# A change to a kernel

A Trainium2 kernel in Tile. Each change is traced through the code before it is run; then its result is given, and at the end why.

## The inputs

From the reference program:

~~~python
D_MODEL = 1024
BATCH = 1
SEQ = 256
DEPTH = 2
GRID_W = 64
CTX_LEN = 256
NORM_EPS = 1e-6
ROPE_THETA = 10000.0
Q_BLOCK = 128
GDN_HEADS = 8
GDN_DK = 64
GDN_DV = 64
GDN_CONV = 5
GDN_CHUNK = 64
GDN_QK_W = GDN_HEADS * GDN_DK
GDN_V_W = GDN_HEADS * GDN_DV
MLA_HEADS = 8
MLA_NOPE = 64
MLA_ROPE = 32
MLA_V = 64
MLA_Q_LORA = 256
MLA_KV_LORA = 128
NA_HEADS = 8
NA_DIM = 64
NA_WIN_H = 8
NA_WIN_W = 16
NA_W = NA_HEADS * NA_DIM
GQA_HEADS = 8
GQA_KV_HEADS = 2
GQA_DIM = 64
D_FF = -(-(8 * D_MODEL) // (3 * 256)) * 256
EVEN_SPLITS = (2 * GDN_QK_W + GDN_V_W, GDN_V_W, 2 * GDN_HEADS, 2 * GDN_HEADS, MLA_Q_LORA, MLA_KV_LORA, MLA_ROPE)
ODD_SPLITS = (NA_W, NA_W, NA_W, GQA_HEADS * GQA_DIM, GQA_KV_HEADS * GQA_DIM, GQA_KV_HEADS * GQA_DIM)
IN_EVEN = sum(EVEN_SPLITS)
IN_ODD = sum(ODD_SPLITS)
MIX_EVEN = GDN_V_W + MLA_HEADS * MLA_V
MIX_ODD = NA_W + GQA_HEADS * GQA_DIM
N_EVEN = (DEPTH + 1) // 2
N_ODD = DEPTH // 2
HEAD_DIM = 64
ATTN_WIDTH = D_MODEL // 2
KV_HEADS = 2
def setup_inputs(seed=0):
    out = dict(first_inputs(seed))
    for name, value in second_inputs(seed + 1).items():
        if name != "x":
            out[name + "_2"] = value
    return out
def setup_inputs(seed=0):
    import zlib
    import numpy as np
    out = dict(_drawn_inputs(seed))
    spreads = {}
    factors = {'mla_q_norm': 4.703,
     'mla_kv_norm': 2.98,
     'na_rpb': 12.351,
     'gqa_q_norm': 4.458,
     'gqa_k_norm': 4.477,
     'conv_ln_b_2': 4.665,
     'gdn_out_norm': 2.921}
    for name, (base, spread) in spreads.items():
        noise = np.random.default_rng([zlib.crc32(name.encode()), seed]).standard_normal(out[name].shape)
        drawn = base * np.exp(spread * noise) if base else spread * noise
        out[name] = jnp.asarray(drawn.astype(out[name].dtype))
    for name, factor in factors.items():
        out[name] = (out[name] * factor).astype(out[name].dtype)
    return out
~~~

## The kernel

This version passes the check below. Parts that the changes do not touch are left out, as marked.

~~~python
import math
from contextlib import ExitStack
import numpy as np
import concourse.bass as bass
import concourse.tile as tile
from concourse import mybir
from concourse._compat import with_exitstack
F32 = mybir.dt.float32
FR = mybir.dt.float32r
BF = mybir.dt.bfloat16
I32 = mybir.dt.int32
AF = mybir.ActivationFunctionType
ALU = mybir.AluOpType
AX = mybir.AxisListType
PSUM = bass.MemoryType.PSUM
DRAM = bass.MemoryType.DRAM
D = 1024
S = 256
EPS = 1e-6
NEG = -1.0e30
def _consts():
    packs = {}
    def put(pack, name, a):
        a = np.asarray(a, np.float32).reshape(128, -1)
        packs.setdefault(pack, []).append((name, a))
# ... lines 26 to 43 left out
    def axial(rot):
        t = np.arange(S)
        n = rot // 4
        inv = (10000.0 ** (-(np.arange(n, dtype=np.float32)) / np.float32(n))).astype(np.float32)
        row = (t // 64).astype(np.float32)
        col = (t % 64).astype(np.float32)
        ang = np.concatenate([row[:, None] * inv, col[:, None] * inv], -1).astype(np.float32)
        cs, sn = np.cos(ang.astype(np.float64)), np.sin(ang.astype(np.float64))
        full = np.concatenate([cs, cs, -sn, sn], -1)
        return full.reshape(2, 128, 2 * rot).transpose(1, 0, 2)
# ... lines 54 to 79 left out
CONST, COFF = _consts()
class Ctx:
    pass
def load_const(K, pack, pool):
    t = sbt(K, [128, CONST[pack].shape[1]], F32, "const_" + pack, 1, pool)
    K.nc.gpsimd.dma_start(t, K.ins["const_" + pack])
    K.cst[pack] = t
def const(K, n):
    pack, a, b = COFF[n]
    return K.cst[pack][:, a:b]
def setup(K, tc, ctx, ins, out):
    K.nc = tc.nc
    K.tc = tc
    K.ins = ins
    K.out = out
    K.n = 0
    K.sb = ctx.enter_context(tc.tile_pool(name="sb", bufs=1))
    K.cur = K.sb
    K.dr = ctx.enter_context(tc.tile_pool(name="dr", bufs=1, space=DRAM))
    K.cst = {}
    K.open = []
    K.np = 2
    K.c = lambda n: const(K, n)
def nm(K, s="t"):
    K.n += 1
    return f"{s}{K.n}"
def sbt(K, shape, dt=F32, tag=None, bufs=1, pool=None):
    return (pool or K.sb).tile(shape, dt, name=nm(K, tag or "u"), tag=tag or nm(K, "one"), bufs=bufs)
def cut(K, shape, dt=F32, tag=None, bufs=1):
    return sbt(K, shape, dt, tag, bufs, K.cur)
class Pool:
    def __init__(self, K, name, side="left"):
        self.K, self.name, self.side = K, name, side
    def __enter__(self):
        K = self.K
        self.cm = K.tc.tile_pool(name=nm(K, self.name), bufs=1, reuse_waits="tile", side=self.side)
        p = self.cm.__enter__()
        self.old = K.cur
        K.cur = p
        return p
    def __exit__(self, *a):
        self.K.cur = self.old
        return self.cm.__exit__(*a)
def opened(K, name, side="left"):
    cm = K.tc.tile_pool(name=nm(K, name), bufs=1, reuse_waits="tile", side=side)
    p = cm.__enter__()
    K.open.append((p, cm))
    return p
def closed(K, p):
    for q, cm in K.open:
        if q is p:
            cm.__exit__(None, None, None)
class On:
    def __init__(self, K, pool):
        self.K, self.pool = K, pool
    def __enter__(self):
        self.old, self.K.cur = self.K.cur, self.pool
    def __exit__(self, *a):
        self.K.cur = self.old
class Banks:
    def __init__(self, K, kinds, alias=()):
        self.K, self.kinds, self.alias = K, kinds, dict(alias)
    def __enter__(self):
        K = self.K
        self.cm = K.tc.tile_pool(name=nm(K, "ps"), bufs=1, space=PSUM, reuse_waits="tile")
        K.ps = self.cm.__enter__()
        K.kinds, K.alias = self.kinds, self.alias
    def __exit__(self, *a):
        return self.cm.__exit__(*a)
def bank(K, kind):
    kind = K.alias.get(kind, kind)
    return K.ps.tile([128, 512], F32, name=nm(K, kind), tag=kind, bufs=K.kinds[kind])
def acc(K):
    return bank(K, "acc")
def aux(K):
    return bank(K, "aux")
KG = 2
class Weights:
    def __init__(self, K, pool, rb, hb, tag=""):
        self.K, self.tag = K, tag
        self.raws, self.parts, self.nr = [], [], 0
        self.pool = pool
        self.turn("V")
        self.add(pool, rb, hb)
    def turn(self, pattern, then=None):
        self.first = pattern if then else ""
        self.rest = then or pattern
        self.nt = 0
    def engine(self):
        n, self.nt = self.nt, self.nt + 1
        c = self.first[n] if n < len(self.first) else self.rest[(n - len(self.first)) % len(self.rest)]
        return self.K.nc.gpsimd if c == "P" else self.K.nc.vector
    def add(self, pool, rb, hb):
        self.raws.append((pool, rb))
        self.parts.append((pool, hb))
        self.order()
    def drop(self):
        self.raws.pop()
        self.parts.pop()
        self.order()
    def order(self):
        def spread(xs):
            at = [((i + 0.5) / n, j) for j, (_, n) in enumerate(xs) for i in range(n)]
            return [xs[j] for _, j in sorted(at)]
        self.ro, self.po = spread(self.raws), spread(self.parts)
    def tiles(self):
        K = self.K
        rp, rn = self.ro[self.nr % len(self.ro)]
        pp, pn = self.po[self.nr % len(self.po)]
        self.nr += 1
        return (sbt(K, [128, KG, 512], F32, "wraw", rn, rp), sbt(K, [128, KG, 512], FR, "whi" + self.tag, pn, pp),
                sbt(K, [128, KG, 512], FR, "wlo" + self.tag, pn, pp))
    def cut(self, raw, hi, lo, eng):
        self.K.nc.scalar.copy(hi, raw)
        (eng or self.engine()).tensor_tensor(lo, raw, hi.bitcast(F32), op=ALU.subtract)
    def load(self, w, kt0, nk, c0, wd, eng=None):
        raw, hi, lo = self.tiles()
        self.K.nc.sync.dma_start(raw[:, :nk, :wd],
                                 w[kt0 * 128:(kt0 + nk) * 128, c0:c0 + wd].rearrange("(k p) n -> p k n", p=128))
        self.cut(raw[:, :nk, :wd], hi[:, :nk, :wd], lo[:, :nk, :wd], eng)
        return hi, lo
    def load2(self, wa, wb, kt0, c0):
        raw, hi, lo = self.tiles()
        for i, w in enumerate((wa, wb)):
            self.K.nc.sync.dma_start(raw[:, :, i * 256:(i + 1) * 256],
                                     w[kt0 * 128:(kt0 + KG) * 128, c0:c0 + 256].rearrange("(k p) n -> p k n", p=128))
        self.cut(raw, hi, lo, None)
        return hi, lo
def split(K, hi, lo, src, hi_eng=None):
    nc = K.nc
    (hi_eng or nc.scalar.copy)(hi, src)
    nc.vector.tensor_tensor(lo, src, hi.bitcast(F32), op=ALU.subtract)
def newton(K, v, post=1.0, tag=""):
# ... lines 213 to 228 left out
def rsqrt(K, ss, scale, eps, post=1.0, tag=""):
    p, n = ss.shape[0], ss.shape[-1]
    v = sbt(K, [128, 1 if n == 1 else 64], F32, "rsv%d" % (n == 1) + tag, 2)[:, :n][:p]
    K.nc.vector.tensor_scalar(v, ss, float(scale), float(eps), op0=ALU.mult, op1=ALU.add)
    return newton(K, v, post, tag)
def rstd2(K, ss, tag=""):
    v = sbt(K, [128, 1], F32, "rsv1" + tag, 2)
    K.nc.vector.tensor_scalar(v, ss[:, 0:1], ss[:, 1:2], D * EPS, op0=ALU.add, op1=ALU.add)
    return newton(K, v, math.sqrt(D), tag)
def mod_begin(K):
# ... lines 239 to 251 left out
    K.grow = [[K.dr.tile([2, D], F32, name=f"grow{l}{i}") for i in range(2)] for l in range(2)]
    K.modc = [sbt(K, [128, 2, 48]) for l in range(2)]
def mod_chunk(K, W, pool, l, n, both=False, rows=1):
    nc = K.nc
    ps = bank(K, "gv")
    row = sbt(K, [5, 512], F32, "mrow", rows, pool)
    nc.gpsimd.dma_start(row[4:5, :], K.ins["b_mod"][l, n * 512:(n + 1) * 512].unsqueeze(0))
    for g in range(0, 8, KG):
        hi, lo = W.load(K.ins["w_mod"][l], g, KG, n * 512, 512, nc.gpsimd if both and g % 4 else None)
        for k in range(KG):
            kt = g + k
            nc.tensor.matmul(ps[:4, :], K.cl[:, kt, :], hi[:, k, :], start=(kt == 0), stop=False)
            nc.tensor.matmul(ps[:4, :], K.cl[:, kt, :], lo[:, k, :], start=False, stop=(kt == 7))
    nc.scalar.copy(row[:4, :], ps[:4, :])
    sec, half = divmod(n, 2)
    sel = K.c("sel")[:5, :]
    ps = bank(K, "gv")
    if sec in (2, 5):
        i = sec // 3
        g = sbt(K, [2, 512], F32, "mgr", 1, pool)
        nc.gpsimd.dma_start(g, K.ins["g_post"][l, i, half * 512:half * 512 + 512].partition_broadcast(2))
        nc.tensor.matmul(ps[:2, :], sel, row, start=True, stop=True)
        nc.vector.tensor_tensor(g, ps[:2, :], g, op=ALU.mult)
        nc.gpsimd.dma_start(K.grow[l][i][:, half * 512:half * 512 + 512], g)
        return
    for f in range(4):
        nc.tensor.matmul(ps[:, 2 * f:2 * f + 2], row[:, f * 128:(f + 1) * 128], sel, start=True, stop=True)
    f0 = sec * 8 + half * 4
    dst = K.modc[l][:, :, f0:f0 + 4]
    src = ps[:, :8].rearrange("p (f s) -> p s f", s=2)
    if sec in (1, 4):
        gain = K.col("pre")[:, (l * 2 + sec // 3) * 8 + half * 4:(l * 2 + sec // 3) * 8 + half * 4 + 4]
        nc.vector.scalar_tensor_tensor(dst, src, 1.0, bc(gain, [128, 2, 4], 1), op0=ALU.add, op1=ALU.mult)
    else:
        nc.vector.tensor_copy(dst, src)
def gate_row(K, l, s, i):
    t = cut(K, [128, D])
    K.nc.gpsimd.dma_start(t, K.grow[l][i][s].partition_broadcast(128))
    return t
def coef_mod(K, l, i, s):
    m = K.modc[l]
    sh, sc = 24 * i, 24 * i + 8
    return lambda k: (m[:, s, sc + k:sc + k + 1], m[:, s, sh + k:sh + k + 1])
def rstd_of(K, h, junk, scale=1.0 / D, eps=EPS):
    nc = K.nc
    ss = sbt(K, [128, 1], F32, "ss", 8)
    nc.scalar.activation(junk, h, AF.Square, accum_out=ss)
    return rsqrt(K, ss, scale, eps)
# ... lines 300 to 314 left out
def norm_tile(K, h, ss, coef, hi, lo, t, row=None):
    r = rstd2(K, ss, "n")
    x = cut(K, [128, D], F32, "xn", 2)
    for q in range(2):
        cs = slice(q * 512, q * 512 + 512)
        if row is not None:
            K.nc.vector.scalar_tensor_tensor(x[:, cs], h[:, cs], r, row[:, cs], op0=ALU.mult, op1=ALU.mult)
        else:
            K.nc.vector.tensor_scalar_mul(x[:, cs], h[:, cs], r)
    to_features(K, x, coef, hi, lo, t)
def squares(K, h, ss, q, tag="yj"):
    j = cut(K, [128, 512], F32, tag, 1)
    K.nc.scalar.activation(j, h[:, q * 512:q * 512 + 512], AF.Square, accum_out=ss[:, q:q + 1])
def post_norm(K, G, hdst, after, sq=True, T=2):
# ... lines 329 to 350 left out
def mm3(K, ps, ah, al, bh, bl, start, stop):
    mm = K.nc.tensor.matmul
    mm(ps, ah, bh, start=start, stop=False)
    mm(ps, ah, bl, start=False, stop=False)
    mm(ps, al, bh, start=False, stop=stop)
def kts(xh, xl, n=None):
    return [(xh[:, k, :], xl[:, k, :]) for k in range(n or xh.shape[1])]
def by_chunk(nc_, T):
    return [(c, t) for c in range(nc_) for t in range(T)]
def by_tile(nc_, T):
    return [(c, t) for t in range(T) for c in range(nc_)]
def linear_tok(K, W, xs, w, chunks, order, consume, kord=None):
    KT = len(xs)
# ... lines 364 to 380 left out
def linear_feat(K, W, xh, xl, w, KT, c0, fts, T, consume, order=None):
# ... lines 382 to 393 left out
def linear_deep(K, W, src, w, KT, lags, consume):
    G = range(0, KT, KG)
# ... lines 396 to 419 left out
def feat_split(K, hi, lo, ps, scale=1.0):
    if scale == 1.0:
        return split(K, hi, lo, ps)
    K.nc.scalar.mul(hi, ps, float(scale))
    K.nc.vector.scalar_tensor_tensor(lo, ps, float(scale), hi.bitcast(F32), op0=ALU.mult, op1=ALU.subtract)
def heads_T(K, src, hi, lo, T, scale=1.0, ps=None):
    ps = aux(K) if ps is None else ps
    for t in range(T):
        K.nc.tensor.transpose(ps[:, t * 128:(t + 1) * 128], src(t), K.ident)
    feat_split(K, hi, lo, ps[:, :T * 128], scale)
def attend(K, pair, t, score, v, O, kinds=("s", "s", "tp", "tp")):
# ... lines 431 to 461 left out
def out_features(K, O, hi, lo, k0, t):
    n = O.shape[-1] // 128
    ps = aux(K)
    for k in range(n):
        K.nc.tensor.transpose(ps[:, k * 128:(k + 1) * 128], O[:, k * 128:(k + 1) * 128], K.ident)
    tk = slice(t * 128, (t + 1) * 128)
    split(K, hi[:, k0:k0 + n, tk], lo[:, k0:k0 + n, tk], ps[:, :n * 128].rearrange("p (k t) -> p k t", k=n))
def bc(ap, shape, axis):
    return ap.unsqueeze(axis).to_broadcast(shape)
def l0_inproj_small(K, W):
    ws = [W.load(K.ins["w_in_even"], g, KG, 2048, 448) for g in range(0, 8, KG)]
    pss = [bank(K, k) for k in ("g", "g", "g", "po")]
    for kt in range(8):
        wh, wl = ws[kt // KG]
        for t in range(4):
            tk = slice(t * 128, (t + 1) * 128)
            mm3(K, pss[t][:, :448], K.uh[:, kt, tk], K.ul[:, kt, tk], wh[:, kt % KG, :448], wl[:, kt % KG, :448],
                kt == 0, kt == 7)
    for t in range(4):
        K.nc.scalar.copy(K.small[:, t, :], pss[t][:, :448])
def l0_first_norm(K, mods):
    nc = K.nc
    X = cut(K, [128, 4, D], F32)
# ... lines 485 to 511 left out
def l0_mla(K, O):
# ... lines 513 to 552 left out
    WK, WQ = Weights(K, K.cur, 1, 1, "k"), Weights(K, K.cur, 1, 1, "q")
# ... lines 554 to 583 left out
            def score(h, t, ps):
                q1, q2, k1, k2 = heads[h]
                tk = slice(t * 128, (t + 1) * 128)
                mm3(K, ps[:, :n], q1[:, tk], q2[:, tk], k1[:, :n], k2[:, :n], True, True)
                return ps[:, :n], None
# ... lines 589 to 613 left out
def gdn_gate(K, W):
    nc = K.nc
    def consume(ci, t, ps):
        g = cut(K, [128, 512], F32, "cvs", 2)
        e = cut(K, [128, 8, 64], F32, "cvo", 2)
        ef = e.rearrange("p h v -> p (h v)")
        nc.scalar.mul(g, ps, 0.5)
        nc.scalar.activation(ef, g, AF.Tanh)
        nc.vector.scalar_tensor_tensor(ef, ef, 1.0, g, op0=ALU.add, op1=ALU.mult)
        nc.gpsimd.tensor_tensor(e, e, bc(K.row("out_norm"), [128, 8, 64], 1), op=ALU.mult)
        nc.gpsimd.dma_start(K.gated[t], ef)
    linear_tok(K, W, kts(K.uh, K.ul), K.ins["w_in_even"], [(1536, 512)], [(0, t) for t in range(4)], consume)
def gdn_norm(K, i):
    nc = K.nc
    ss = cut(K, [128, 32], F32, "nss", 1)
    x = K.qkv[i]
    for t in range(4):
        sq = cut(K, [128, 512], F32, "gsq", 1)
        nc.scalar.activation(sq, x[:, t, :], AF.Square)
        nc.vector.tensor_reduce(ss[:, t * 8:(t + 1) * 8], sq.rearrange("p (h d) -> p h d", h=8), axis=AX.X, op=ALU.add)
    r = rsqrt(K, ss, 1.0, EPS, 1.0 if i else 0.125)
    for t in (1, 0, 3, 2):
        xv = x[:, t, :].rearrange("p (h d) -> p h d", h=8)
        (nc.vector if t % 2 else nc.gpsimd).tensor_tensor(xv, xv, bc(r[:, t * 8:(t + 1) * 8], [128, 8, 64], 2), op=ALU.mult)
# ... lines 638 to 661 left out
    K.g, K.beta = g, beta
    K.eg, K.ekd, K.glc = [], [], []
# ... lines 664 to 683 left out
def gdn_decay(K, t, d, bufs):
    nc = K.nc
    sx = "fb"[d]
    R = cut(K, [128, 8, 64], F32, "gR", 2)
# ... lines 688 to 691 left out
    nc.tensor.matmul(ps, K.identb, bc(K.negb[d], [128, 8, 64], 1), start=False, stop=True)
    E = cut(K, [128, 8, 64], F32, "gE", bufs)
# ... lines 694 to 696 left out
def gdn_matrices(K, second):
    nc = K.nc
    E = {}
# ... lines 700 to 730 left out
def gdn_invert(K, X, tmps):
    nc = K.nc
    L = cut(K, [128, 2, 1024], F32, "gL")
    X = X.rearrange("p (d x) c -> p d (x c)", d=2)
    l0 = cut(K, [128, 1024], F32, "b4", 2)
    nc.gpsimd.memset(X, 0.0)
    for d in range(2):
        nc.gpsimd.memset(X[:, d, 0:1024:33], 1.0)
        scr = K.dr.tile([4, 32, 32, 32], F32, name=f"scr{d}")
# ... lines 740 to 755 left out
    for d in (1, 0):
        P = K.P[d]
        scr = K.dr.tile([4, 32, 32, 32], F32, name=f"scx{d}")
# ... lines 759 to 764 left out
        XT = cut(K, [128, 4, 8, 32], F32, "b4", 2)
        Y = cut(K, [128, 4, 8, 32], F32, "b4", 2)
# ... lines 767 to 797 left out
def gdn_operands(K, d, t):
    nc = K.nc
    q, k, v = K.qkv
    P = K.P[d]
# ... lines 802 to 806 left out
    nc.vector.tensor_tensor(ke, tv(k), sc(K.eg[d]), op=ALU.mult)
    nc.vector.tensor_tensor(qe, tv(q), sc(K.eg[d]), op=ALU.mult)
# ... lines 809 to 826 left out
    Q = cut(K, [128, 8, 64], F32, "gQ", 2)
    nc.sync.dma_start(Q, K.Qd[d, t].rearrange("p (h c) -> p h c", h=8))
    return u, wq, kd, Q
def gdn_o(K, t, a, o, ps):
    if (t, a) in K.owritten:
        K.nc.vector.tensor_tensor(K.O[o, t, :], K.O[o, t, :], ps[o], op=ALU.add)
    else:
        K.owritten.add((t, a))
        K.nc.scalar.copy(K.O[o, t, :], ps[o])
# ... lines 836 to 866 left out
def gdn_run(K):
    K.owritten = set()
    for i in range(4):
        for d in range(2):
            t = i if d == 0 else (1, 0, 3, 2)[i]
            ops = gdn_operands(K, d, t)
            for a in ((0, 1) if d == 0 else (1, 0)):
                gdn_state(K, d, i == 0 and a == d, t, a, *ops, K.S[d])
def gdn_post(K):
    nc = K.nc
    for s in range(2):
        ss = cut(K, [128, 16], F32, "goss", 2)
        gts = []
        for t in (2 * s, 2 * s + 1):
            gt = cut(K, [128, 512], F32, "ggt", 2)
            nc.gpsimd.dma_start(gt[:64], K.gated[t][64:])
            nc.gpsimd.dma_start(gt[64:], K.gated[t][:64])
            gts.append(gt)
            sq = cut(K, [128, 512], F32, "gosq", 1)
            nc.scalar.activation(sq, K.O[:, t, :], AF.Square)
            nc.vector.tensor_reduce(ss[:, t % 2 * 8:t % 2 * 8 + 8], sq.rearrange("p (h d) -> p h d", h=8), axis=AX.X,
                                    op=ALU.add)
        r = rsqrt(K, ss, 1.0 / 64, EPS)
        for t in (2 * s, 2 * s + 1):
            ov = K.O[:, t, :].rearrange("p (h d) -> p h d", h=8)
            nc.vector.tensor_tensor(ov, ov, bc(r[:, t % 2 * 8:t % 2 * 8 + 8], [128, 8, 64], 2), op=ALU.mult)
            nc.gpsimd.tensor_tensor(K.O[:, t, :], K.O[:, t, :], gts[t % 2], op=ALU.mult)
def gdn_out(K, gh, gl):
    for t in range(4):
        tp = aux(K)
        for p in range(4):
            K.nc.tensor.transpose(tp[:, p * 128:(p + 1) * 128], K.O[:, t, p * 128:(p + 1) * 128], K.c("swap"))
        tk = slice(t * 128, (t + 1) * 128)
        split(K, gh[:, :, tk], gl[:, :, tk], tp.rearrange("p (q t) -> p q t", q=4))
def ffn_feat(K, W, l, T, hT, between):
    nc = K.nc
    wg, wu = K.ins["w_ffn_gate"][l], K.ins["w_ffn_up"][l]
    for f0 in range(0, 22, 2):
        ps4 = [acc(K) for _ in range(4)]
        def mms(cs, g, wh, wl, js):
            for j in js:
                fs = slice(j % 2 * 256 + j // 2 * 128, j % 2 * 256 + j // 2 * 128 + 128)
                for k in range(KG):
                    mm3(K, ps4[j][:, cs], wh[:, k, fs], wl[:, k, fs], K.uh[:, g + k, cs], K.ul[:, g + k, cs],
                        g + k == 0, g + k == 7)
        if f0 == 0:
            ws = [(g, *W.load2(wg, wu, g, f0 * 128)) for g in range(0, 8, KG)]
            for cs in (slice(0, T // 2), slice(T // 2, T)):
                for j in range(4):
                    for w in ws:
                        mms(cs, *w, [j])
        else:
            for g in range(0, 8, KG):
                mms(slice(0, T), g, *W.load2(wg, wu, g, f0 * 128), range(4))
        for f in range(2):
            s = cut(K, [128, 512], F32, "sg", 2)
            nc.scalar.activation(s[:, :T], ps4[2 * f][:, :T], AF.Silu)
            nc.vector.tensor_tensor(hT[:, f0 + f, :T], ps4[2 * f + 1][:, :T], s[:, :T], op=ALU.mult)
        between(f0 // 2)
def ffn_tok(K, W, T, xs, ws, nf, act, mh, ml):
# ... lines 927 to 931 left out
            def mms(t, g, wh, wl):
                tk = slice(t * 128, (t + 1) * 128)
                for k in range(KG):
                    mm3(K, pt[t][:, :wd], xs[g + k][0][:, tk], xs[g + k][1][:, tk], wh[:, k, :wd], wl[:, k, :wd],
                        g + k == 0, g + k == 7)
# ... lines 937 to 952 left out
def per_head_norm(K, x, H, g):
    nc = K.nc
    sq = cut(K, [128, 8, 64], F32, "phs", 1)
    ss = cut(K, [128, 8], F32, "phn", 2)
    nc.scalar.activation(sq[:, :H], x, AF.Square)
    nc.vector.tensor_reduce(ss[:, :H], sq[:, :H], axis=AX.X, op=ALU.add)
    r = rsqrt(K, ss[:, :H], 1.0 / 64, EPS)
    nc.vector.tensor_tensor(x, x, bc(r, [128, H, 64], 2), op=ALU.mult)
    nc.gpsimd.tensor_tensor(x, x, bc(g, [128, H, 64], 1), op=ALU.mult)
def rope_tok(K, x, H, n, cc, ns, eng, tag):
    hf = n // 2
    a = cut(K, [128, H, n], F32, tag + "a", 1)
    b = cut(K, [128, H, n], F32, tag + "b", 1)
    eng.tensor_tensor(a, x[:, :, :n], bc(cc, [128, H, n], 1), op=ALU.mult)
    eng.tensor_tensor(b[:, :, :hf], x[:, :, hf:n], bc(ns[:, :hf], [128, H, hf], 1), op=ALU.mult)
    eng.tensor_tensor(b[:, :, hf:], x[:, :, :hf], bc(ns[:, hf:], [128, H, hf], 1), op=ALU.mult)
    eng.tensor_tensor(x[:, :, :n], a, b, op=ALU.add)
def pairs_T(K, x, n, hi, lo, tk, scale=1.0):
    ps = aux(K)
    for p in range(n):
        K.nc.tensor.transpose(ps[:, p * 128:(p + 1) * 128], x[:, p * 128:(p + 1) * 128], K.ident)
    feat_split(K, hi[:, :n, tk], lo[:, :n, tk], ps[:, :n * 128].rearrange("p (q t) -> p q t", q=n), scale)
def score_of(K, qh, ql, kh, kl, n, r, tk, ps):
    mm3(K, ps[:, :n], qh[r, tk], ql[r, tk], kh[r, :n], kl[r, :n], True, True)
    return ps[:, :n]
def l1_mixer(K, W, oh, ol):
# ... lines 979 to 987 left out
    def tok(t):
        return slice(t * 128, (t + 1) * 128)
# ... lines 990 to 1016 left out
    O = [cut(K, [128, 1024]) for _ in range(2)]
    def na(t):
        for pair in range(4):
            def score(h, t, ps):
                b = cut(K, [128, 256], F32, "nab", 4)
                nc.gpsimd.dma_start(b, K.ins["rpbx"][h, t * 128:(t + 1) * 128, :])
                r = slice((h % 2) * 64, (h % 2) * 64 + 64)
                ps = score_of(K, qh[:, pair], ql[:, pair], kh[:, pair], kl[:, pair], 512, r, tok(t), ps)
                nc.vector.tensor_tensor(ps[:, 256:], ps[:, 256:], b, op=ALU.add)
                return ps, None
            attend(K, pair, t, score, lambda h, j: vn[:, j, h * 64:h * 64 + 64], O[t][:, pair * 128:(pair + 1) * 128])
    def gqa(t):
        for pair in range(4):
            g = pair // 2
            def score(h, t, ps):
                r = slice((h % 2) * 64, (h % 2) * 64 + 64)
                return score_of(K, gqh[:, pair], gql[:, pair], gkh[:, g], gkl[:, g], 512, r, tok(t), ps), None
            attend(K, pair, t, score, lambda h, j: vg[:, j, g * 64:g * 64 + 64],
                   O[t][:, 512 + pair * 128:640 + pair * 128])
    linear_tok(K, W, xs, w, chunks, [(c, t) for c in (1, 2) for t in range(4)] + [(0, 2), (0, 3)],
               consume)
    na(0)
    linear_tok(K, W, xs, w, chunks, [(4, t) for t in range(4)] + [(3, 2), (3, 3)], consume)
    na(1)
    for n in range(9, 10):
        mod_chunk(K, W, K.cur, 1, n, True)
    for t in range(2):
        gqa(t)
# ... lines 1045 to 1055 left out
    K.rc, K.rs = cut(K, [128, 2, 16]), cut(K, [128, 2, 16])
# ... lines 1057 to 1078 left out
def s_conv(K, i, oh, ol):
# ... lines 1080 to 1094 left out
    def pool(c, ps):
        u = up[:, c, :]
        nc.scalar.copy(u[:, 16:], ps[:, :256])
        s = [cut(K, [128, 272], F32, "pls", 2) for _ in range(2)]
        cur, step = u, 1
        for lev in range(2 if c == 0 else 4):
            nxt = s[lev % 2]
            last = lev == (1 if c == 0 else 3)
            r = slice(64, 128) if last else slice(0, 128)
            lo = 2 * step - 1
            nc.gpsimd.tensor_tensor(nxt[r, lo:], cur[r, lo:], cur[r, lo - step:272 - step], op=ALU.add)
            prev, cur, step = cur, nxt, 2 * step
        x = px[:, c, :]
        ic = K.c("invcnt").rearrange("p (c t) -> p c t", c=2)[:, c, :]
        nc.gpsimd.tensor_tensor(x[:64], prev[:64, 16:], ic[:64], op=ALU.mult)
        nc.gpsimd.tensor_tensor(x[64:], cur[64:, 16:], ic[64:], op=ALU.mult)
        nc.gpsimd.tensor_tensor(x, x, u[:, 16:], op=ALU.subtract)
    def pool_out(c):
        po = aux(K)
        for q in range(2):
            r = slice(q * 64, q * 64 + 64)
            nc.tensor.matmul(po[r, :256], gw[r, c, :], px[r, c, :], start=True, stop=True)
        y = cut(K, [128, 256], F32, "ply", 1)
        nc.vector.tensor_scalar_mul(y, po[:, :256], psc[:, i, c:c + 1])
        split(K, oh[:, 6 + c, :], ol[:, 6 + c, :], y)
    def conv(c):
        o = cv[:, c, :]
        if c == 1:
            nc.gpsimd.tensor_scalar(o, yp[:, c, 0:256], dw[:, i, c, 0:1], dwb[:, i, c:c + 1], op0=ALU.mult, op1=ALU.add)
            for j in range(1, 31):
                m = cut(K, [128, 256], F32, "cvm", 2)
                nc.gpsimd.tensor_scalar(m, yp[:, c, j:j + 256], dw[:, i, c, j:j + 1], None, op0=ALU.mult)
                nc.gpsimd.tensor_tensor(o, o, m, op=ALU.add)
            return
        nc.vector.tensor_scalar(o, yp[:, c, 0:256], dw[:, i, c, 0:1], dwb[:, i, c:c + 1], op0=ALU.mult, op1=ALU.add)
        for j in range(1, 31):
            nc.vector.scalar_tensor_tensor(o, yp[:, c, j:j + 256], dw[:, i, c, j:j + 1], o, op0=ALU.mult, op1=ALU.add)
# ... lines 1132 to 1158 left out
    def consume(f, ps):
        if f < 2:
            nc.scalar.mul(a[:, f, :], ps[:, :256], 0.5)
        elif f < 4:
            th = cut(K, [128, 256], F32, "cth", 2)
            nc.scalar.activation(th, ps[:, :256], AF.Tanh, scale=0.5)
            nc.vector.scalar_tensor_tensor(yp[:, f - 2, 30:], th, 1.0, a[:, f - 2, :], op0=ALU.add, op1=ALU.mult)
        else:
            pool(f - 4, ps)
# ... lines 1168 to 1204 left out
def s_topk(K, t, idx, mask):
    nc = K.nc
    n = 128 * (t + 1)
    ca = K.c("causal").rearrange("p (t s) -> p t s", t=2)[:, t, :n]
    wk = idx[t][:, :n]
    nc.vector.tensor_tensor(wk, wk, ca, op=ALU.add)
    m8 = cut(K, [128, 8], F32, "m8", 2)
    for _ in range(8):
        nc.vector.max(m8, wk)
        nc.vector.match_replace(wk, m8, wk, -3.0e38)
    nc.vector.tensor_scalar(wk, wk, -2.0e38, NEG, op0=ALU.is_gt, op1=ALU.mult)
    nc.vector.tensor_tensor(mask[:, :n], wk, ca, op=ALU.add)
def s_attend(K, g, t, qh, ql, kh, kl, mask, U, O):
    nc = K.nc
    n = 128 * (t + 1)
    tk = slice(t * 128, t * 128 + 128)
    v = U[:, :, 640 + g * 64:704 + g * 64]
    Og = O[:, g * 256:g * 256 + 256].rearrange("p (x h d) -> p h x d", x=2, h=2)
    for hh in range(2):
        r = slice(hh * 64, hh * 64 + 64)
        ps = bank(K, "s")
        for x in range(2):
            cs = slice(x * n, x * n + n)
            nc.tensor.matmul(ps[:, cs], K.identb, mask[:, :n], start=True, stop=False)
            mm3(K, ps[:, cs], qh[r, 2 * g + x, tk], ql[r, 2 * g + x, tk], kh[r, g, :n], kl[r, g, :n], False, True)
        nmx, sm = cut(K, [128, 2], F32, "anx", 4), cut(K, [128, 2], F32, "asm", 4)
        nc.vector.tensor_reduce(nmx, ps[:, :2 * n].rearrange("p (x s) -> p x s", x=2), axis=AX.X, op=ALU.max, negate=True)
        p, pt = cut(K, [128, 512], F32, "p", 3), cut(K, [128, 512], F32, "pt", 3)
        tp = bank(K, "tp")
        for x in range(2):
            cs = slice(x * n, x * n + n)
            nc.scalar.activation(p[:, cs], ps[:, cs], AF.Exp, bias=nmx[:, x:x + 1], accum_out=sm[:, x:x + 1])
        for j in range(2 * (t + 1)):
            nc.tensor.transpose(tp[:, j * 128:(j + 1) * 128], p[:, j * 128:(j + 1) * 128], K.ident)
        (nc.vector.tensor_copy if hh else nc.scalar.copy)(pt[:, :2 * n], tp[:, :2 * n])
        po = bank(K, "po")
        for x in range(2):
            for j in range(t + 1):
                nc.tensor.matmul(po[:, x * 64:x * 64 + 64], pt[:, x * n + j * 128:x * n + j * 128 + 128], v[:, j, :],
                                 start=(j == 0), stop=(j == t))
        rs = cut(K, [128, 2], F32, "rs", 4)
        nc.vector.reciprocal(rs, sm)
        nc.vector.tensor_tensor(Og[:, hh], po[:, :128].rearrange("p (x d) -> p x d", x=2), bc(rs, [128, 2, 64], 2),
                                op=ALU.mult)
def s_mixer(K, W, i, xh, xl, oh, ol):
    nc = K.nc
    w = K.ins["w_in_2"][i]
    U = cut(K, [128, 2, 1872])
    idx = [cut(K, [128, 256]) for _ in range(2)]
    mask = [cut(K, [128, 256], BF) for _ in range(2)]
    chunks = [(1360, 512), (848, 512), (336, 512), (0, 336)]
    def consume(ci, t, ps):
        c0, wd = chunks[ci]
        nc.scalar.copy(U[:, t, c0:c0 + wd], ps[:, :wd])
    xs = kts(xh, xl)
    cons, conv, pool_out, finish = s_conv(K, i, oh, ol)
    linear_feat(K, W, xh, xl, w, 8, 1872, list(range(4)), 256, cons, [1, 3, 0, 2])
    linear_tok(K, W, xs, w, chunks, by_chunk(4, 2), consume)
    kh, kl = cut(K, [128, 2, 256], FR), cut(K, [128, 2, 256], FR)
    qh, ql = cut(K, [128, 4, 256], FR), cut(K, [128, 4, 256], FR)
    kds = []
    for t in range(2):
        x = U[:, t, 0:640].rearrange("p (h d) -> p h d", d=64)
        rope_tok(K, x, 10, 16, K.rc[:, t, :], K.rs[:, t, :], nc.vector, "rq")
        kds.append(cut(K, [128, 2, 2, 64], F32, "akd", 2))
        nc.vector.tensor_copy(kds[t], bc(U[:, t, 512:640].rearrange("p (h d) -> p h d", d=64), [128, 2, 2, 64], 2))
    with Pool(K, "ix"):
        s_index(K, U, idx, mask)
    for t, kd in enumerate(kds):
        tk = slice(t * 128, t * 128 + 128)
        pairs_T(K, kd.rearrange("p g x d -> p (g x d)"), 2, kh, kl, tk)
        pairs_T(K, U[:, t, 0:512], 4, qh, ql, tk, 0.125)
    linear_feat(K, W, xh, xl, w, 8, 1872, [4, 5], 256, cons)
    conv(1)
    conv(0)
    finish()
    with Pool(K, "at"):
        O = [cut(K, [128, 512]) for _ in range(2)]
        def att(t):
            for g in range(2):
                s_attend(K, g, t, qh, ql, kh, kl, mask[t], U, O[t])
            out_features(K, O[t], oh, ol, 0, t)
        att(0)
        for c in range(2):
            pool_out(c)
        att(1)
def ple_product(K, W, i, pp):
    nc = K.nc
    ph, pl = cut(K, [128, 2, 256], FR), cut(K, [128, 2, 256], FR)
    pt = cut(K, [128, 2, 256])
    nc.gpsimd.dma_start(pt, K.ins["p_2"][i, 0].rearrange("(t p) f -> p t f", p=128))
    for t in range(2):
        pairs_T(K, pt[:, t, :], 2, ph, pl, slice(t * 128, t * 128 + 128))
    def consume(c, t, ps):
        nc.scalar.copy(pp[:, t, c * 512:c * 512 + 512], ps)
    return lambda: linear_tok(K, W, kts(ph, pl), K.ins["ple_proj_2"][i], [(0, 512), (512, 512)], by_chunk(2, 2), consume)
def ple(K, W, i, xh, xl, pp, h, after=None, out=None):
    nc = K.nc
    sss = {}
    def consume(c, t, ps):
        cs = slice(c * 512, c * 512 + 512)
        e = cut(K, [128, 512], F32, "ple", 2)
        nc.scalar.activation(e, ps, AF.Tanh, scale=0.5)
        nc.vector.scalar_tensor_tensor(e, e, 1.0, pp[:, t, cs], op0=ALU.add, op1=ALU.mult)
        nc.vector.scalar_tensor_tensor(h[t][:, cs], e, 0.5, h[t][:, cs], op0=ALU.mult, op1=ALU.add)
        if out is not None:
            nc.sync.dma_start(out[0, t * 128:(t + 1) * 128, cs], h[t][:, cs])
        else:
            if t not in sss:
                sss[t] = cut(K, [128, 2], F32, "yss", 4)
            squares(K, h[t], sss[t], c)
            if c == 1:
                return lambda: after(t, sss[t])
    linear_tok(K, W, kts(xh, xl), K.ins["ple_gate_2"][i], [(0, 512), (512, 512)], by_chunk(2, 2), consume)
@with_exitstack
def body(ctx, tc, ins, out, dbg=None, stop=None):
    K = Ctx()
    setup(K, tc, ctx, ins, out)
    K.dbg = (lambda n, ap: dbg(K, n, ap)) if dbg else (lambda n, ap: None)
    nc = K.nc
    mod_begin(K)
    cols = sbt(K, [128, ins["cols"].shape[1]])
    nc.scalar.dma_start(cols, ins["cols"])
    K.col = lambda n: cols[:, _COLS[n][0]:_COLS[n][1]]
    load_const(K, "id", K.sb)
    K.ident = K.c("ident")
    rows = sbt(K, [128, ins["rows"].shape[1]])
    nc.gpsimd.dma_start(rows, ins["rows"][0].partition_broadcast(128))
    K.row = lambda n: rows[:, _ROWS[n][0]:_ROWS[n][1]]
    K.Qd = {(d, t): K.dr.tile([128, 512], F32, name=f"Qd{d}{t}") for d in range(2) for t in range(4)}
    K.gated = [K.dr.tile([128, 512], F32, name=f"gated{t}") for t in range(4)]
    h = layer0(K)
    layer1(K, h)
    for t in range(2):
        K.dbg(f"h1_{t}", h[t])
    second(K, h)
def l0_mixer(K, W, Om):
    nc = K.nc
    with Pool(K, "c0") as c0:
        K.ones = cut(K, [128, 64])
        nc.gpsimd.memset(K.ones, 1.0)
        K.S = [cut(K, [128, 4, 128]) for _ in range(2)]
        with Pool(K, "qkv"):
            K.small = cut(K, [128, 4, 448])
            K.qkv = [cut(K, [128, 4, 512]) for _ in range(3)]
            with Pool(K, "pq") as pP:
                K.P = [cut(K, [128, 4, 8, 64]) for _ in range(2)]
                pX = opened(K, "X", "right")
                K.uh, K.ul = sbt(K, [128, 8, 512], FR, pool=pX), sbt(K, [128, 8, 512], FR, pool=pX)
                W.add(pX, 1, 2)
                with Pool(K, "n0", "right") as p0:
                    W.add(p0, 4, 1)
                    W.turn("V")
                    def mods():
                        for n in range(4):
                            mod_chunk(K, W, K.cur, 0, n, rows=3)
                        load_const(K, "gdn", pX)
                        load_const(K, "l0", c0)
                    l0_first_norm(K, mods)
                    W.drop()
                    W.turn("V")
                K.identb = sbt(K, [128, 128], BF, pool=pX)
                nc.gpsimd.tensor_copy(K.identb, K.ident)
                K.negb = []
                for n in ("neg_f", "neg_b"):
                    t = sbt(K, [128, 64], BF, pool=pX)
                    nc.gpsimd.tensor_copy(t, K.c(n))
                    K.negb.append(t)
                with Pool(K, "gin", "right") as pg:
                    K.xcs = []
                    for i in range(2):
                        x = cut(K, [128, 2, 260])
                        nc.gpsimd.memset(x[:, :, 0:2], 0.0)
                        nc.gpsimd.memset(x[:, :, 258:260], 0.0)
                        K.xcs.append(x)
                    l0_inproj_small(K, W)
                    with On(K, pP):
                        gdn_gates(K)
                    with Pool(K, "gq") as pq:
                        with On(K, pg):
                            gdn_conv(K, W, 4, 4, True)
                        with Pool(K, "g1"):
                            gdn_norm(K, 1)
                            gdn_matrices(K, False)
                        with On(K, pg):
                            gdn_conv(K, W, 0, 4, True)
                        gdn_norm(K, 0)
                        gdn_matrices(K, True)
                        with Pool(K, "g2"):
                            gdn_invert(K, Om, K.S)
                        with On(K, pg):
                            W.turn("P")
                            gdn_conv(K, W, 8, 4, False)
                            gdn_gate(K, W)
                            W.turn("V")
                W.drop()
                closed(K, pX)
                K.po = opened(K, "o", "right")
                K.O = sbt(K, [128, 4, 512], pool=K.po)
                with Pool(K, "g3"):
                    for d in range(2):
                        nc.gpsimd.memset(K.S[d], 0.0)
                    gdn_run(K)
                    gdn_post(K)
                    with Pool(K, "mla", "right"):
                        l0_mla(K, Om)
                        for n in range(4, 12):
                            mod_chunk(K, W, K.po, 0, n, True)
def layer0(K):
    nc = K.nc
    ins = K.ins
    K.W = W = Weights(K, opened(K, "w", "right"), 2, 2)
    pmo = opened(K, "mo", "right")
    Om = sbt(K, [128, 4, 512], pool=pmo)
    with Banks(K, {"g": 3, "s": 2, "tp": 1, "po": 1, "gv": 1}, {"acc": "s", "aux": "g"}):
        l0_mixer(K, W, Om)
    K.ph = opened(K, "h")
    h = [sbt(K, [128, D], pool=K.ph) for _ in range(2)]
    K.px5 = opened(K, "x5")
    K.uh, K.ul = sbt(K, [128, 8, 512], FR, pool=K.px5), sbt(K, [128, 8, 512], FR, pool=K.px5)
    K.phc = opened(K, "hc")
    hc = [sbt(K, [128, D], pool=K.phc) for _ in range(2)]
    hh = hc + h
    for nme, hs in (("ctx", hc), ("x", h)):
        for t in range(2):
            nc.gpsimd.dma_start(hs[t], ins[nme][0, t * 128:(t + 1) * 128, :])
    st = lambda t: 1 if t < 2 else 0
    with Banks(K, {"acc": 5, "aux": 2, "gv": 1}):
        with Pool(K, "tmp"):
            mh, ml = cut(K, [128, 8, 512], FR), cut(K, [128, 8, 512], FR)
            gdn_out(K, mh[:, 0:4], ml[:, 0:4])
            for t in range(4):
                out_features(K, Om[:, t, :], mh, ml, 4, t)
            K.dbg("gh", mh[:, 0:4])
            K.dbg("mh", mh[:, 4:8])
            closed(K, K.po)
            closed(K, pmo)
            K.px = opened(K, "w", "right")
            W.add(K.px, 1, 2)
            G = [gate_row(K, 0, s, 0) for s in range(2)]
            linear_tok(K, W, kts(mh, ml), ins["w_out_even"], [(0, 512), (512, 512)], by_chunk(2, 4),
                       post_norm(K, lambda t: G[st(t)], lambda t: hh[t],
                                 lambda t, ss: norm_tile(K, hh[t], ss, coef_mod(K, 0, 1, st(t)), K.uh, K.ul, t), T=4),
                       )
            for t in range(4):
                K.dbg(f"hm0_{t}", hh[t])
        with Pool(K, "ff"):
            hT = cut(K, [128, 22, 512])
            W.turn("PPPP", "V")
            with Pool(K, "sg"):
                ffn_feat(K, W, 0, 512, hT, lambda i: mod_chunk(K, W, K.cur, 1, i) if i < 8 else None)
            with Pool(K, "ffd"):
                G = [gate_row(K, 0, s, 1) for s in range(2)]
                def src(g, nk):
                    xh, xl = cut(K, [128, KG, 512], FR, "dxh", 3), cut(K, [128, KG, 512], FR, "dxl", 3)
                    split(K, xh[:, :nk], xl[:, :nk], hT[:, g:g + nk, :])
                    return xh, xl
                linear_deep(K, W, src, ins["w_ffn_down"][0], 22, [0, 1, 1, 2],
                            post_norm(K, lambda t: G[st(t)], lambda t: hh[t],
                                      lambda t, ss: norm_tile(K, hh[t], ss, coef_mod(K, 1, 0, st(t)), K.uh, K.ul, t), T=4))
                for n in range(8, 9):
                    mod_chunk(K, W, K.cur, 1, n, True)
        for t in range(4):
            K.dbg(f"h0_{t}", hh[t])
    closed(K, K.phc)
    closed(K, K.px)
    W.drop()
    return h
def silu_mul(K):
    def act(m, pg, pu):
        K.nc.scalar.activation(m, pg, AF.Silu)
        K.nc.vector.tensor_tensor(m, pu, m, op=ALU.mult)
    return act
def relu_square(K):
    def act(m, p):
        K.nc.scalar.activation(m, p, AF.Relu)
        K.nc.vector.tensor_tensor(m, m, m, op=ALU.mult)
    return act
def mix_banks(K):
    return Banks(K, {"acc": 2, "aux": 1, "s": 2, "tp": 2, "po": 1}, {"gv": "aux"})
def ffn_banks(K):
    return Banks(K, {"acc": 5, "aux": 3}, {"gv": "aux"})
def layer1(K, h):
    nc = K.nc
    ins = K.ins
    W = K.W
    K.px = opened(K, "w", "right")
    W.add(K.px, 1, 2)
    with Pool(K, "l1o"):
        load_const(K, "rest", K.cur)
        oh, ol = cut(K, [128, 8, 256], FR), cut(K, [128, 8, 256], FR)
        W.turn("PPPPPP", "V")
        with mix_banks(K), Pool(K, "l1"):
            l1_mixer(K, W, oh, ol)
        bk = ffn_banks(K)
        bk.__enter__()
        K.dbg("oh", oh)
        closed(K, K.px)
        W.drop()
        pa = opened(K, "a", "right")
        K.uh, K.ul = sbt(K, [128, 8, 256], FR, pool=pa), sbt(K, [128, 8, 256], FR, pool=pa)
        K.pa = pa
        K.px = opened(K, "w", "right")
        W.add(K.px, 2, 6)
        with Pool(K, "tmp"):
            G = gate_row(K, 1, 0, 0)
            linear_tok(K, W, kts(oh, ol), ins["w_out_odd"][0], [(0, 512), (512, 512)], by_tile(2, 2),
                       post_norm(K, lambda t: G, lambda t: h[t],
                                 lambda t, ss: norm_tile(K, h[t], ss, coef_mod(K, 1, 1, 0), K.uh, K.ul, t)))
            for n in range(10, 12):
                mod_chunk(K, W, K.cur, 1, n, True)
    closed(K, K.px5)
    K.ppp = opened(K, "pp")
    K.pp = sbt(K, [128, 2, D], pool=K.ppp)
    for t in range(2):
        K.dbg(f"hm1_{t}", h[t])
    with Pool(K, "ff"):
        mh, ml = cut(K, [128, 22, 256], FR), cut(K, [128, 22, 256], FR)
        W.turn("PPPPPPPP", "VVP")
        with Pool(K, "sg"):
            ffn_tok(K, W, 2, kts(K.uh, K.ul), (ins["w_ffn_gate"][1], ins["w_ffn_up"][1]), 2816,
                    silu_mul(K), mh, ml)
        with Pool(K, "tmp"):
            G = gate_row(K, 1, 0, 1)
            R = row_tile(K, ins["norm_mix_pre_2"][0])
            product = ple_product(K, W, 0, K.pp)
            rope2_tables(K, K.ppp)
            linear_deep(K, W, lambda g, nk: (mh[:, g:g + nk], ml[:, g:g + nk]), ins["w_ffn_down"][1], 22, [0, 5],
                        post_norm(K, lambda t: G, lambda t: h[t],
                                  lambda t, ss: norm_tile(K, h[t], ss, None, K.uh, K.ul, t, R)))
            W.turn("P")
            product()
    bk.__exit__(None, None, None)
def row_tile(K, ap):
    t = cut(K, [128, D])
    K.nc.gpsimd.dma_start(t, ap.partition_broadcast(128))
    return t
def second(K, h):
    nc = K.nc
    ins = K.ins
    W = K.W
    xh, xl = K.uh, K.ul
    ctx = ExitStack()
    p2 = ctx.enter_context(Pool(K, "s"))
    load_const(K, "rest", p2)
    K.identb = cut(K, [128, 128], BF)
    nc.gpsimd.tensor_copy(K.identb, K.ident)
    pp = K.pp
    for i in range(2):
        with Pool(K, "so"):
            oh, ol = cut(K, [128, 8, 256], FR), cut(K, [128, 8, 256], FR)
            closed(K, K.px)
            W.drop()
            K.px = opened(K, "w", "right")
            W.add(K.px, 1, 2)
            W.turn("PPPP", "V")
            with mix_banks(K), Pool(K, "sU"):
                s_mixer(K, W, i, xh, xl, oh, ol)
            closed(K, K.px)
            W.drop()
            K.px = opened(K, "w", "right")
            W.add(K.px, 2, 6)
            bk = ffn_banks(K)
            bk.__enter__()
            K.dbg(f"so{i}", oh)
            with Pool(K, "tmp"):
                G = row_tile(K, ins["norm_mix_post_2"][i])
                R = row_tile(K, ins["norm_mlp_pre_2"][i])
                linear_tok(K, W, kts(oh, ol), ins["w_out_2"][i], [(0, 512), (512, 512)], by_tile(2, 2),
                           post_norm(K, lambda t: G, lambda t: h[t],
                                     lambda t, ss: norm_tile(K, h[t], ss, None, xh, xl, t, R)),
                           [4, 5, 6, 7, 0, 1, 2, 3])
        for t in range(2):
            K.dbg(f"shm{i}_{t}", h[t])
        with Pool(K, "ff"):
            mh, ml = cut(K, [128, 32, 256], FR), cut(K, [128, 32, 256], FR)
            W.turn("PPPPPPPP", "VVP")
            with Pool(K, "sg"):
                ffn_tok(K, W, 2, kts(xh, xl), (ins["w_up_2"][i],), 4096, relu_square(K), mh, ml)
            with Pool(K, "tmp"):
                G = row_tile(K, ins["norm_mlp_post_2"][i])
                linear_deep(K, W, lambda g, nk: (mh[:, g:g + nk], ml[:, g:g + nk]), ins["w_down_2"][i], 32, [0, 5],
                            post_norm(K, lambda t: G, lambda t: h[t],
                                      lambda t, ss: to_features(K, h[t], None, xh, xl, t), sq=False))
        for t in range(2):
            K.dbg(f"shf{i}_{t}", h[t])
        with Pool(K, "tmp"):
            if i == 0:
                R = row_tile(K, ins["norm_mix_pre_2"][1])
                product = ple_product(K, W, 1, pp)
                ple(K, W, i, xh, xl, pp, h,
                    lambda t, ss: norm_tile(K, h[t], ss, None, xh, xl, t, R))
                W.turn("P")
                product()
            else:
                ple(K, W, i, xh, xl, pp, h, out=K.out)
        bk.__exit__(None, None, None)
        for t in range(2):
            K.dbg(f"s{i}_{t}", h[t])
    ctx.close()
    closed(K, K.px)
    closed(K, K.pa)
    closed(K, K.W.pool)
    closed(K, K.ppp)
    closed(K, K.ph)
_DIRECT = ["x", "ctx", "w_mod", "b_mod", "w_ffn_gate", "w_ffn_up", "w_ffn_down", "w_in_odd", "w_out_odd",
           "p_2", "positions_2", "w_in_2", "conv_pw_2", "pool_w_2", "w_out_2", "w_up_2", "w_down_2",
           "ple_proj_2", "ple_gate_2", "norm_mix_post_2", "norm_mlp_post_2", "norm_mix_pre_2", "norm_mlp_pre_2"]
_SQUEEZE = ["w_in_even", "w_out_even"]
def _cols(v):
    v = np.asarray(v)
    return np.moveaxis(v.reshape(v.shape[:-1] + (-1, 128)), -1, 0)
def _na_index():
    q = np.arange(S)
    qr, qc = q[:, None] // 64, q[:, None] % 64
    kr, kc = q[None, :] // 64, q[None, :] % 64
    start = np.clip(qc - 8, 0, 64 - 16)
    inside = (kc >= start) & (kc < start + 16)
    at = (kr - qr + 7) * 31 + (kc - qc + 15)
    return np.where(inside, at, 15 * 31)
def _arrays(i):
    i = {k: np.asarray(v) for k, v in i.items()}
    a = {}
    for n in _DIRECT:
        a[n] = i[n]
    for n in _SQUEEZE:
        a[n] = i[n][0]
    for n, v in CONST.items():
        a["const_" + n] = v
    a["ccols"] = np.stack([_cols(i["c"][0]), _cols(i["c_ctx"])], -1)
    a["g_post"] = np.stack([i["g_post_mix"], i["g_post_ffn"]], 1)
    wq = i["mla_w_q_up"][0].reshape(256, 8, 96)
    a["w_q"] = np.concatenate([wq, wq[:, :, 80:96], wq[:, :, 64:80]], -1).reshape(256, 1024)
    wkv = i["mla_w_kv_up"][0].reshape(128, 8, 2, 64)
    a["w_kv"] = wkv.transpose(2, 0, 1, 3).reshape(256, 512)
    cols = {
        "mla_qn": _cols(i["mla_q_norm"][0]), "mla_kvn": _cols(i["mla_kv_norm"][0]),
        "conv": np.moveaxis(_cols(i["gdn_conv"][0]), 1, 2),
        "pre": _cols(np.stack([i["g_pre_mix"], i["g_pre_ffn"]], 1)),
        "dw": np.moveaxis(_cols(i["conv_dw_2"]), 2, 3), "dwb": _cols(i["conv_b_2"]),
        "lng": _cols(i["conv_ln_g_2"]), "lnb": _cols(i["conv_ln_b_2"]), "psc": _cols(i["pool_scale_2"]),
    }
    a["cols"] = np.concatenate([v.reshape(128, -1) for v in cols.values()], 1)
    a["rows"] = np.concatenate([i[n].reshape(-1) for n in
                                ("gdn_a_log", "gdn_dt_bias", "gdn_out_norm", "gqa_q_norm", "gqa_k_norm")])[None]
    rpb = np.concatenate([i["na_rpb"][0].reshape(8, -1), np.full((8, 1), NEG, np.float32)], 1)
    a["rpbx"] = np.take(rpb, _na_index(), axis=1)
    out = {}
    for n, v in a.items():
        v = np.ascontiguousarray(v)
        out[n] = v.astype(np.int64) if v.dtype.kind in "iu" else v
    return out
_ROWS = {"a_log": (0, 16), "dt_bias": (16, 32), "out_norm": (32, 96), "gqa_qn": (96, 160), "gqa_kn": (160, 224)}
_COLS = {}
# ... lines 1659 to 1663 left out
def kernel(**inputs):
# ... lines 1665 to 1668 left out
    for name, a in _arrays(inputs).items():
        arrays[f"in_{name}_dram"] = a
        ins[name] = nc.dram_tensor(f"in_{name}_dram", a.shape, mybir.dt.from_np(a.dtype), kind="ExternalInput").ap()
    out = nc.dram_tensor("out_0_dram", (1, S, D), F32, kind="ExternalOutput").ap()
# ... lines 1673 to 1677 left out
~~~

## The check

Each version is built for the chip and then run in the instruction-level simulator with its race detector on. The run must end, and the outputs must be finite and agree with the reference within bounds. A version can fail by a data race, a semaphore race, a deadlock, NaN or inf, wrong values, a read of memory that it has not written, or a refusal by the build. The simulator fills memory that was never written with NaN and refuses most reads of bytes that still belong to an earlier tile. Tile gives a tile its slot at its first write; tiles of one tag take their slots in the order in which the code first writes them, while other ready work may be reordered; a deadlock over slots is found when the kernel is built.

## Change 1, to the kernel above

~~~diff
--- before.py
+++ after.py
@@ -1408,7 +1408,7 @@
                     gdn_post(K)
                     with Pool(K, "mla", "right"):
                         l0_mla(K, Om)
-                        for n in range(4, 12):
+                        for n in range(4, 10):
                             mod_chunk(K, W, K.po, 0, n, True)
 def layer0(K):
     nc = K.nc
@@ -1452,7 +1452,7 @@
             hT = cut(K, [128, 22, 512])
             W.turn("PPPP", "V")
             with Pool(K, "sg"):
-                ffn_feat(K, W, 0, 512, hT, lambda i: mod_chunk(K, W, K.cur, 1, i) if i < 8 else None)
+                ffn_feat(K, W, 0, 512, hT, lambda i: mod_chunk(K, W, K.cur, i < 8, i if i < 8 else i + 2) if i < 10 else None)
             with Pool(K, "ffd"):
                 G = [gate_row(K, 0, s, 1) for s in range(2)]
                 def src(g, nk):
~~~

### Trace

1. Hunks.
- Hunk 1: `range(4, 12)` becomes `range(4, 10)` in the "mla" block. Layer 0 chunks 10 and 11 no longer run there, which removes 8 `W.load` calls, two uses each of tags "mrow" and "mgr" in K.po, four "gv" bank uses and the writes of `K.grow[0][1]`.
- Hunk 2: the `between` callback of `ffn_feat` now calls `mod_chunk(K, W, K.cur, i < 8, i if i < 8 else i + 2)` for i < 10. It touches pool "sg", the single "gv" bank of `{"acc": 5, "aux": 2, "gv": 1}`, the W slots, and the layer index, now a bool.

2. Which chunks run? `for f0 in range(0, 22, 2)` gives `f0 // 2` = 0..10.
- Trip 0: l=True, n=0. Trip 7: l=True, n=7.
- Trip 8: l=False, n=10. Trip 9: l=False, n=11. Trip 10: None.
- Layer 0 now runs 0..3 in `mods`, 4..9 in "mla", then 10 and 11; each of 0..11 once. Layer 1 still runs 0..7 here and 8 in "ffd". Nothing is lost or repeated.

3. What do n=10 and 11 write, and who reads it? `divmod(10, 2)` = (5, 0) and `divmod(11, 2)` = (5, 1), so `sec in (2, 5)` holds and i = 5 // 3 = 1. `nc.gpsimd.dma_start(K.grow[l][i][:, half * 512:half * 512 + 512], g)` fills both halves of `K.grow[0][1]`.
- The printed reader is `gate_row(K, 0, s, 1)` in "ffd", after `ffn_feat` returns, so both halves are written earlier in program order.
- The other gate, `gate_row(K, 0, s, 0)`, reads `K.grow[0][0]`, written by n=4, 5 and still in "mla".
- `coef_mod(K, 0, 1, ...)` reads columns 24..39 of `K.modc[0]`, written by sec 3 and 4 (n=6..9), also still in "mla".

4. Is the now close DRAM write and read ordered? The Trainium skill's DMA page says two DMAs on one queue are not ordered for completion; the reader must wait on the writer's semaphore. `K.grow` entries are tiles of the DRAM pool `K.dr`, written and read through Tile, which tracks read-after-write by tile access history and emits that wait. The two half writes overlap the full-row read, so both are predecessors.

5. Can a bool serve as index? `K.grow[l]` and `K.modc[l]` are Python lists, where True is 1 and False is 0. `(l * 2 + sec // 3) * 8` is integer arithmetic: for l=True, n=2, (2 + 0) * 8 = 16, the old value. `K.ins["b_mod"][l, ...]` and `K.ins["w_mod"][l]` index an access pattern; a Python bool is an int and satisfies an integer test or an index conversion. The code of that indexing is not printed, so a small doubt about a refusal remains, with no line supporting one.

6. Does "sg" grow? "mrow" is `[5, 512]` with one slot and already used by trips 0..7. "mgr" is `[2, 512]` with one slot and used by n=4, 5 of layer 1. Chunks 10 and 11 reuse both slots, so there are no added bytes. K.po still meets both tags through n=4..9.

7. Can one "gv" bank stall? The first tile is filled by 16 matmuls, then drained by `nc.scalar.copy(row[:4, :], ps[:4, :])`. The second is written by the `sel` matmul and drained by the VectorE multiply. Each user finishes without needing a later one. The acc banks are independent: four of five per trip, read by Silu and the multiply before `between`.

8. Weight slots: `nr` is 8 lower from the end of "mla" until trip 9. In "ff" the parts order is base, px, base, px (2 + 2 slots); `f0 == 0` holds four pairs together, and any four consecutive loads use each slot once, whatever the phase. Raw order is base, px, base; a raw slot frees after its own `cut`. `linear_tok` is partly left out, but a shift of 8 is 0 modulo 4, so its parts phase is unchanged. After trip 9 the count equals the old one, so `linear_deep` sees the old phase.

9. Engines: `both` is False, so `eng` is None and `engine()` returns VectorE once the four "P" turns are spent. `lo` is SBUF to SBUF, legal there. GpSimd only issues DMAs in the moved chunks and touches no PSUM. `nc.vector.tensor_tensor(g, ps[:2, :], g, ...)` has one PSUM input, within the rule.

10. Lifetimes: `K.cl` and `sel` are needed later than before for layer 0, but layer 1 chunks in the same trips and n=8 in "ffd" use the same names, so they are alive. After "sg" closes, with `reuse_waits="tile"` an "ffd" tile on the bytes of "mgr" waits for the "mgr" store. Removing the two chunks from "mla" takes away only waits for their own tiles.

11. Weighing: no certain fault appears. The riskiest new access is the nearby read of `K.grow[0][1]`, closed by its being a tracked `K.dr` tile and by `gate_row(K, 0, s, 1)` following trip 9. The bool index leaves a small residue. The forecast is that the version passes.

Verdict before the run: it passes the check (chance of passing: 90 in 100).

### Result

The version passed the check.

## Why change 1 passed

A near version read memory that it had not written, or went out of bounds:

~~~text
RuntimeError: Attempt to read data for sbuf tensor u9_74 (id: 10) accessed memory that's uninitialized
~~~

From that version to this one:

~~~diff
--- before.py
+++ after.py
@@ -1409,5 +1409,5 @@
                     with Pool(K, "mla", "right"):
                         l0_mla(K, Om)
-                        for n in range(4, 8):
+                        for n in range(4, 10):
                             mod_chunk(K, W, K.po, 0, n, True)
 def layer0(K):
@@ -1453,5 +1453,5 @@
             W.turn("PPPP", "V")
             with Pool(K, "sg"):
-                ffn_feat(K, W, 0, 512, hT, lambda i: mod_chunk(K, W, K.cur, 1, i) if i < 8 else None)
+                ffn_feat(K, W, 0, 512, hT, lambda i: mod_chunk(K, W, K.cur, i < 8, i if i < 8 else i + 2) if i < 10 else None)
             with Pool(K, "ffd"):
                 G = [gate_row(K, 0, s, 1) for s in range(2)]
~~~

Layer 0's twelve modulation chunks must each run before their product is read, and the reads come at several different times; two of them decide this change. `norm_tile(..., coef_mod(K, 0, 1, st(t)), ...)` runs after `w_out_even`, before `ffn_feat`, and reads columns 24..39 of `K.modc[0]`; `f0 = sec * 8 + half * 4` puts columns 32..39 in chunks 8 and 9. `for n in range(4, 10)` keeps those two in "mla", ahead of that read. Chunks 10 and 11 have `sec` 5: they write only `K.grow[0][1]`, first read by `gate_row(K, 0, s, 1)` in "ffd". Running them as trips 8 and 9 of `ffn_feat` is therefore early enough, and Tile's tracking of the `K.dr` tile orders store and load.

The near version had `range(4, 8)` and only `mod_chunk(K, W, K.cur, 1, i)` in the callback, so layer 0 chunks 8..11 ran nowhere. Its message names an SBUF tensor `u9_74`, read uninitialized. The only lasting SBUF output of the missing chunks is `K.modc[0]`, an untagged `sbt` tile made early, as the name with prefix `u` and a low number fits; its columns 32..39 were unwritten. `K.grow[0][1]` would also have stayed unwritten for a later read (not run).

The deciding rule comes from the code and the message: every column read must be written by an earlier chunk.

On a chip. No chip run of this version is shown, and a pass in the simulator leaves that open.

The trace in hindsight. The forecast was right. Step 3 decided it, by matching chunks 6..9 to columns 24..39 and chunks 10 and 11 to `K.grow[0][1]`, each with its reader; step 2 showed that no chunk is lost or repeated. Step 8 is false in "`nr` is 8 lower from the end of "mla" until trip 9": chunk 10 makes four loads in trip 8, so the gap is 8 through trip 7, 4 after trip 8 and 0 after trip 9. All three are 0 modulo 4, so its slot argument stands. Step 10 is false in "layer 1 chunks in the same trips": trips 8 and 9 run only layer 0 chunks, and the layer 1 chunks there are in trips 0..7; n=8 in "ffd" comes later and uses the same names, so its conclusion stands. The pass settles step 5's doubt: the bool index builds and selects the right layer. Step 8 leaned on the partly omitted `linear_tok` and `linear_deep`, and step 10 on the omitted place where `K.cl` and `sel` are made.

To carry over. When chunks of a precomputation are moved later, compute for each moved index which columns or rows it writes and find their first reader; check also that every index still runs exactly once.
